# A change to a kernel

A Trainium2 kernel in raw Bass. Each change is traced through the code before it is run; then its result is given, and at the end why.

## The inputs

From the reference program:

~~~python
D_MODEL = 2048
BATCH = 1
SEQ = 256
DEPTH = 1
GRID_W = 64
CTX_LEN = 256
N_MIXERS = 3
N_LAYERS_A = (DEPTH + 2) // N_MIXERS
N_LAYERS_B = (DEPTH + 1) // N_MIXERS
N_LAYERS_C = DEPTH // N_MIXERS
NORM_EPS = 1e-6
ROPE_THETA = 10000.0
SSM_D_INNER = 2 * D_MODEL
SSM_HEAD_DIM = 64
SSM_HEADS = SSM_D_INNER // SSM_HEAD_DIM
SSM_STATE = 128
SSM_GROUPS = 8
SSM_CONV = 3
SSM_CHUNK = 128
SSM_CONV_DIM = SSM_D_INNER + 2 * SSM_GROUPS * SSM_STATE
SSM_IN_DIM = SSM_D_INNER + SSM_CONV_DIM + 2 * SSM_HEADS
HEAD_DIM = 128
WIN_HEADS = D_MODEL // HEAD_DIM
WIN_KV_HEADS = 4
WINDOW = 128
BLOCK = 128
DIFF_HEADS = D_MODEL // (2 * HEAD_DIM)
MOE_GROUPS = 4
MOE_EXPERTS_PER_GROUP = 8
MOE_EXPERTS = MOE_GROUPS * MOE_EXPERTS_PER_GROUP
MOE_TOP_K = 2
MOE_D_FF = D_MODEL // 4
MOE_BLOCK = 128
F32 = jnp.float32
kernel_name = "hybrid_ssd_swa_diffattn_hmoe_dit"
~~~

The reference program's inputs, by name, type and shape:

~~~text
x: float32 [1, 256, 2048]
c: float32 [1, 2048]
ctx: float32 [1, 256, 2048]
c_ctx: float32 [2048]
ada_w: float32 [1, 2048, 12288]
ada_b: float32 [1, 12288]
norm_g: float32 [1, 2, 2048]
ssm_w_in: float32 [1, 2048, 10368]
ssm_conv_w: float32 [1, 3, 6144]
ssm_conv_b: float32 [1, 6144]
ssm_a_log: float32 [1, 2, 64]
ssm_dt_bias: float32 [1, 2, 64]
ssm_d: float32 [1, 64]
ssm_norm_g: float32 [1, 4096]
ssm_w_out: float32 [1, 4096, 2048]
win_w_qkv: float32 [0, 2048, 3072]
win_q_g: float32 [0, 128]
win_k_g: float32 [0, 128]
win_sinks: float32 [0, 16]
win_w_out: float32 [0, 2048, 2048]
diff_w_qkv: float32 [0, 2048, 6144]
diff_q_g: float32 [0, 128]
diff_k_g: float32 [0, 128]
diff_lam: float32 [0, 4, 128]
diff_subln_g: float32 [0, 256]
diff_w_out: float32 [0, 2048, 2048]
moe_w_group: float32 [1, 2048, 4]
moe_b_group: float32 [1, 4]
moe_w_expert: float32 [1, 2048, 32]
moe_b_expert: float32 [1, 32]
moe_w_gate: float32 [1, 32, 2048, 512]
moe_w_up: float32 [1, 32, 2048, 512]
moe_w_down: float32 [1, 32, 512, 2048]
~~~

## The kernel

This version passes the check below. Parts that the changes do not touch are left out, as marked.

~~~python
from contextlib import ExitStack
import numpy as np
import concourse.bass as bass
from concourse import mybir
F32 = mybir.dt.float32
F32R = mybir.dt.float32r
I32 = mybir.dt.int32
U32 = mybir.dt.uint32
ALU = mybir.AluOpType
ACT = mybir.ActivationFunctionType
AX_X = mybir.AxisListType.X
P = 128
EPS = 1e-6
NEG = -1.0e30
CHUNKS = [("B", 0), ("C", 0), ("x", 0), ("z", 0), ("z", 1), ("x", 1), ("z", 2), ("z", 3), ("x", 2), ("x", 3)]
NCH = len(CHUNKS)
CONV_AT = {0: 0, 1: 1, 2: 2, 5: 3, 8: 4, 9: 5}
TURN_AT = {0: 0, 2: 1, 5: 2, 8: 3, 9: 4}
NCONV, NTURN = len(CONV_AT), len(TURN_AT)
TURN_BEFORE = {0: -1, 2: 1, 5: 0, 8: 2, 9: 3}
NADA = 8
ADA_STEP = {0: 0, 1: 1, 2: 2, 3: 3, 5: 4, 6: 5, 7: 6, 8: 7}
LOADS = [("w", 0)] + [t for n in range(NCH - 1) for t in [("w", n + 1)] + ([("a", ADA_STEP[n])] if n in ADA_STEP else [])]
RAW = 3
SLOTS = 64
def build(nc, t):
    D = t["x"].shape[2]
    L = t["x"].shape[1]
    LC = t["ctx"].shape[1]
    T = L + LC
    KC = D // P
    TT = L // P
    DI = t["ssm_norm_g"].shape[1]
    IC = DI // P
    HEADS = t["ssm_d"].shape[1]
    CD = t["ssm_conv_w"].shape[2]
    GN = (CD - DI) // 2
    GROUPS = GN // P
    R = HEADS // GROUPS
    GC = IC // GROUPS
    NG, NE, EPG = t["moe_w_group"].shape[2], t["moe_w_expert"].shape[2], t["moe_w_expert"].shape[2] // t["moe_w_group"].shape[2]
    FF = t["moe_w_gate"].shape[3]
    FC = FF // P
    ROWS = 2 * L
    RPAD = ROWS + SLOTS
# ... lines 46 to 49 left out
    PRE = ADA1 + 1
    assert PRE % RAW == 0 and len(LOADS) % RAW == 0
    OUT0 = PRE + len(LOADS) * GROUPS
    M_OUT = 1 + NCH * GROUPS
    HALF = R // 2
    QW = KC // 4
    NQ = 4
    NT = 2 * NQ + FC
    WC = 3 * P
    w_in = t["ssm_w_in"][0].rearrange("(k p) n -> p k n", p=P)
    ada_w = t["ada_w"][0].rearrange("(k p) n -> p k n", p=P)
    def ada_tile(blk, q):
        return ada_w[:, 4 * q:4 * q + 4, bass.ds(512 * blk, 512)]
# ... lines 63 to 67 left out
    def w_in_at(g, n):
        kind, c = CHUNKS[n]
        return {"z": Z0 + 512 * g + P * c, "x": X0 + 512 * g + P * c, "B": B0 + P * g, "C": C0 + P * g}[kind]
    def conv_col(g, n):
        kind, c = CHUNKS[n]
        return {"x": GC * g + c, "B": IC + g, "C": IC + GROUPS + g}[kind]
    with ExitStack() as ctx:
        def sb(name, shape, dt=F32):
            return ctx.enter_context(nc.sbuf_tensor(name, shape, dt))
        def sem(name):
            return ctx.enter_context(nc.semaphore(name))
        ident = sb("ident", [P, P])
        ones = sb("ones", [P, P])
        tri_up = sb("tri_up", [P, P])
        tri_lo = sb("tri_lo", [P, P])
        pidx = sb("pidx", [P, 1])
        packs = sb("packs", [P, 3, P])
        adab = packs[:, 0, 0:96]
        g0col, g1col = packs[:, 1, 96:112], packs[:, 1, 112:128]
        ngcol = packs[:, 2, 96:128]
# ... lines 88 to 103 left out
        KB = 1024
        base = (nc.sbuf_base + 63) // 64 * 64
        ARENA = 197 * KB
        arena = ctx.enter_context(nc.sbuf_tensor("arena", [P, (ARENA + 64) // 4], F32))
        def at(name, kb, shape, dt=F32):
            size = int(np.prod(shape[1:])) * 4
            assert kb * KB + size <= ARENA, name
            return nc.alloc_sbuf_tensor_at(name, shape, dt, offset=base + int(kb * KB))
# ... lines 112 to 151 left out
        x1 = at("x1", 0, [P, TT, D])
# ... lines 153 to 157 left out
        iota_r = at("iota_r", 194, [P, RPAD])
        strict = at("strict", 193, [P, P])
        iota_e = at("iota_e", 51, [P, NE])
        rt = at("rt", 48, [P, TT, 11, NE])
        pick = at("pick", 186, [P, TT, 3, NE])
        rs = at("rs", 184, [P, 12, NE])
        ridx = at("ridx", 187, [P, TT, 2, 8], U32)
        onehot = at("onehot", 32, [P, TT, ROWS], F32R)
        h2h = at("h2h", 120, [P, TT, D], F32R)
        h2l = at("h2l", 136, [P, TT, D], F32R)
        wonehot = at("wonehot", 36, [P, TT, ROWS])
        oh_tmp = at("oh_tmp", 40, [P, TT, ROWS])
        xgT = at("xgT", 52, [P, KC, RPAD])
        wt = [at(f"wt{j}", kb, [P, D]) for j, kb in enumerate((88, 96, 104, 112, 152, 160, 168, 176, 120, 128, 136, 144))]
        osb = at("osb", 16, [P, 2, 512])
        gate5_b = at("gate5_b", 24, [P, D])
        xe = at("xe", 44, [P, KC, SLOTS])
        gsb = at("gsb", 48, [P, FF])
        gT = at("gT", 184, [P, ROWS // P, L])
        itab = at("itab", 188, [1, 3 * P], I32)
        hdn = at("hdn", 190, [P, FC, SLOTS])
        gtanh = at("gtanh", 191, [P, FC, SLOTS])
        gsil = at("gsil", 192, [P, FC, SLOTS])
        ys = at("ys", 88, [P, ROWS // P, D])
        ctmp = at("ctmp", 128, [P, 2, 512])
        fin = at("fin", 132, [P, 2, 512])
        banks = [ctx.enter_context(nc.psum_tensor(f"bank{i}", [P, 512], F32)) for i in range(8)]
        TURN, CBK, STK = banks[3], banks[4], [banks[5], banks[4]]
        ADAK = banks[2]
        cum_d = nc.dram_tensor("cum_d", (P, L), F32, kind="Internal").ap()
        y_d = nc.dram_tensor("y_d", (DI, L), F32, kind="Internal").ap()
        mod1_d = nc.dram_tensor("mod1_d", (2, NB1 * 512), F32, kind="Internal").ap()
        mod2_d = nc.dram_tensor("mod2_d", (ADA2 // 4, 512), F32, kind="Internal").ap()
        rows_d = nc.dram_tensor("rows_d", (RPAD, 2, D // 2), F32, kind="Internal").ap()
        mod_d = nc.dram_tensor("mod_d", (ADA2, P), F32, kind="Internal").ap()
        s_pack = sem("s_pack")
        s_x = sem("s_x")
# ... lines 195 to 289 left out
        s_tabc = sem("s_tabc")
        s_tabr = sem("s_tabr")
        s_place = sem("s_place")
        s_gTp = sem("s_gTp")
        s_gTv = sem("s_gTv")
        s_rwl = sem("s_rwl")
        s_iota = sem("s_iota")
        s_xg = sem("s_xg")
        s_xgA = sem("s_xgA")
        s_xgV = sem("s_xgV")
        s_tab = sem("s_tab")
        s_v = sem("s_v")
# ... lines 302 to 304 left out
        s_gc = sem("s_gc")
        s_gt = sem("s_gt")
        s_th2 = sem("s_th2")
        s_gs = sem("s_gs")
        s_hd = sem("s_hd")
        s_dn = [sem(f"s_dn{h}") for h in range(2)]
        s_oA = sem("s_oA")
        s_oV = sem("s_oV")
        s_osf = sem("s_osf")
        s_ost = sem("s_ost")
        s_ysl = [sem(f"s_ysl{i}") for i in range(4)]
        s_g5 = sem("s_g5")
        s_fy = sem("s_fy")
        s_f1 = sem("s_f1")
        s_f2 = sem("s_f2")
        s_out = [sem(f"s_out{i}") for i in range(2)]
        block = ctx.enter_context(nc.Block())
        def a_view(slot):
            return raw[:, slot, :].rearrange("p (k n) -> p k n", k=4)
        def w_view(ring, slot):
            return ring[:, slot, :].rearrange("p (k n) -> p k n", k=KC)
        def raw_of(pos):
            return pos % RAW
        def raw_count(idx3, pos):
            return 16 * (idx3 + pos // RAW + 1)
        POS = {x: i for i, x in enumerate(LOADS)}
        def group_raw(g):
            return PRE // RAW + (len(LOADS) // RAW) * g
        @block.sync
        def _(sp):
# ... lines 335 to 375 left out
            def group_loads(g, first=False):
                for pos, (kind, n) in enumerate(LOADS):
                    slot_free(g, pos, first)
                    if kind == "w" and CHUNKS[n] == ("z", 0):
                        src = w_in[:, :, bass.ds(g * 256 + g * 256, P)]
                    elif kind == "w":
                        src = w_in[:, :, bass.ds(w_in_at(g, n), P)]
                    else:
                        src = ada_tile(2 * g + (NB1 + n // 4), n % 4)
                    sp.dma_start(a_view(raw_of(pos)) if kind == "a" else w_view(raw, raw_of(pos)), src).then_inc(s_raw[raw_of(pos)], 16)
# ... lines 386 to 388 left out
            def y_load(g):
                for i in range(2):
                    sp.wait_ge(s_yst[i], 16 * 2 * (g + 1) + 16)
                sp.dma_start(yraw[:, GC * g:GC * g + GC, :],
                             y_d[512 * g:512 * g + 512, :].rearrange("(c p) t -> p c t", p=P)).then_inc(s_yld[g], 16)
# ... lines 394 to 418 left out
            def up_gate(e, j):
                src, q = (w_gate, w_up)[j % 2], j // 2
                sp.dma_start(wt[j][:, :].rearrange("p (c n) -> p c n", c=QW),
                             src[e, :, QW * q:QW * q + QW, :].rearrange("o p c n -> (o p) c n")).then_inc(s_wt[j], 16)
            def down(e, f):
                sp.dma_start(wt[2 * NQ + f][:, :], w_down[e, :, f:f + 1, :].rearrange("o p f n -> (o p) (f n)")
                             ).then_inc(s_wt[2 * NQ + f], 16)
# ... lines 426 to 434 left out
            sp.wait_ge(s_xg, KC)
            for f in range(FC):
                down(slice(0, 1), f)
            sp.dma_start(gate5_b[:, :], mod_d[3 * KC:4 * KC, :].rearrange("a b -> (a b)").partition_broadcast(P)).then_inc(s_g5, 16)
            sp.wait_ge(s_tab, 1)
            nblk = sp.value_load(itab[0:1, 2 * P:2 * P + 1], min_val=2, max_val=P)
            with sp.Fori(1, nblk) as b:
# ... lines 442 to 445 left out
                for f in range(FC):
                    for h in range(2):
                        sp.wait_ge(s_dn[h], b * FC + (f + 1 - FC))
                    down(bass.ds(e, 1), f)
            sp.wait_ge(s_ost, nblk * 32)
            for i in range(4):
                sp.dma_start(ys[:, :, 512 * i:512 * i + 512],
                             rows_d[0:ROWS, i % 2, 512 * (i // 2):512 * (i // 2) + 512].rearrange("(a p) d -> p a d", p=P)
                             ).then_inc(s_ysl[i], 16)
            for q in range(4 * TT):
                nb, tt = q // TT, q % TT
                sp.wait_ge(s_f2, q + 1)
                sp.dma_start(t["out"][0, tt * P:(tt + 1) * P, nb * 512:nb * 512 + 512], fin[:, q % 2, :]).then_inc(s_out[q % 2], 16)
            for i in range(2):
                sp.wait_ge(s_out[i], 16 * 2 * TT)
        @block.gpsimd
        def _(pool):
            pool.memset(ident[:, :], 0.0).then_inc(s_const, 1)
            pool.memset(ones[:, :], 1.0).then_inc(s_const, 1)
            pool.iota(pidx[:, :], pattern=[[0, 1]], base=0, channel_multiplier=1,
                      allow_small_or_imprecise_dtypes=True).then_inc(s_const, 1)
            pool.wait_ge(s_const, 3)
            pool.affine_select(out=ident[:, :], in_=ident[:, :], compare_op=ALU.not_equal, fill=1.0, base=0,
# ... lines 469 to 479 left out
            def load_bc(s, hf):
                for d in range(2):
                    src = cum_d[bass.ds(R * s + (d * HEADS + HALF * hf), HALF), :].rearrange("a b -> (a b)").partition_broadcast(P)
                    dst = bc[:, d * HALF:(d + 1) * HALF, :].rearrange("p a b -> p (a b)")
                    pool.dma_start(dst, src).then_inc(s_bc, 16)
            def group_io(s):
                pool.wait_ge(s_seg, 2 * s + 1)
                pool.wait_ge(s_ebc, 2 * s + 1)
                load_bc(s, 1)
                for c in range(GC):
                    pool.wait_ge(s_fin2, GC * s + c + 1)
                    pool.dma_start(y_d[bass.ds(512 * s + P * c, P), :], ybuf[:, c % 2, :]).then_inc(s_yst[c % 2], 16)
# ... lines 492 to 515 left out
            pool.iota(iota_r[:, :], pattern=[[1, RPAD]], base=0, channel_multiplier=0,
                      allow_small_or_imprecise_dtypes=True).then_inc(s_iota, 1)
            pool.iota(iota_e[:, :], pattern=[[1, NE]], base=0, channel_multiplier=0,
                      allow_small_or_imprecise_dtypes=True).then_inc(s_iota, 1)
            pool.affine_select(out=strict[:, :], in_=ones[:, :], compare_op=ALU.is_gt, fill=0.0, base=0,
                               pattern=[[1, P]], channel_multiplier=-1).then_inc(s_iota, 1)
            pool.memset(xgT[:, :, ROWS:RPAD], 0.0).then_inc(s_iota, 1)
            pool.wait_ge(s_tab, 1)
            nblk = pool.value_load(itab[0:1, 2 * P:2 * P + 1], min_val=2, max_val=P)
            pool.sem_inc(s_osf, 1)
            with pool.Fori(0, nblk) as b:
                start = pool.value_load(itab[0:1, bass.ds(b + P, 1)], min_val=0, max_val=ROWS)
                pool.wait_ge(s_oA, b + 2)
                pool.wait_ge(s_oV, b + 2)
                for h in range(2):
                    pool.dma_start(rows_d[bass.ds(start, SLOTS), h:h + 1, :].rearrange("s h n -> s (h n)"),
                                   osb[SLOTS * h:SLOTS * h + SLOTS, :, :].rearrange("s c n -> s (c n)")).then_inc(s_ost, 16)
                pool.wait_ge(s_ost, b * 32 + 32)
                pool.sem_inc(s_osf, 1)
        @block.scalar
        def _(act):
            act.wait_ge(s_pk, 1)
# ... lines 538 to 546 left out
            for tt in range(4):
                act.activation(xrows[:, tt, :], xrows[:, tt, :], ACT.Copy, scale=rstd[:, tt:tt + 1]).then_inc(s_xn, 1)
            for blk in range(NB1):
                act.wait_ge(s_a1e, blk + 1)
# ... lines 551 to 556 left out
            def conv_hi(g, n):
                m = NCH * g + (n + 1)
                pos = POS[("w", n)]
                act.wait_ge(s_raw[raw_of(pos)], raw_count(group_raw(g), pos))
                if not (isinstance(g, int) and g == 0 and n == 0):
                    act.wait_ge(s_win, m - 1)
                act.activation(whi[:, (n + 1) % 2, :], raw[:, raw_of(pos), :], ACT.Copy).then_inc(s_hi, 1)
# ... lines 564 to 576 left out
            def tanh_of(g, n):
                w = T if CHUNKS[n][0] in "Bx" else L
                act.wait_ge(s_drain, NCH * g + (n + 1))
                act.activation(th[:, n % 2, 0:w], cv[:, n % 2, 0:w], ACT.Tanh).then_inc(s_th, 1)
            def turn_store(g, n):
                i = TURN_AT[n]
                act.wait_ge(s_T, NTURN * g + (i + 1))
                if n == 0:
                    act.activation(btok[:, :, :], TURN[:, 0:2 * P].rearrange("p (t n) -> p t n", t=2), ACT.Copy).then_inc(s_Tev, 1)
                else:
                    c = CHUNKS[n][1]
                    act.activation(xtok[:, :, P * c:P * c + P], TURN[:, :].rearrange("p (t n) -> p t n", t=4), ACT.Copy).then_inc(s_Tev, 1)
            def decays(s, hf):
                i = 2 * s + (hf + 1)
                act.wait_ge(s_seg, i)
                act.activation(wts[:, :, :], wts[:, :, :], ACT.Exp).then_inc(s_expw, 1)
                act.wait_ge(s_bc, 32 * i)
                if hf == 1:
                    act.wait_ge(s_y, GC * s + 2)
                act.activation(ce[:, :, :], bc[:, :, :], ACT.Exp).then_inc(s_ebc, 1)
# ... lines 597 to 632 left out
            def ada_row(g, j):
                act.wait_ge(s_asum, 2 * g + (j + 1))
                act.activation(arow[0:1, :], ADAK[0:1, :], ACT.Copy).then_inc(s_adaev, 1)
                act.wait_ge(s_adaev, 2 * g + (j + 1))
                act.dma_start(mod2_d[bass.ds(2 * g + j, 1), :], arow[0:1, :]).then_inc(s_ads, 16)
# ... lines 638 to 662 left out
            for tt in range(TT):
                act.activation(h2h[:, tt, :], h2[:, tt, :], ACT.Copy).then_inc(s_h2h, 1)
            for tt in range(TT):
                act.wait_ge(s_gmax, tt + 1)
# ... lines 667 to 671 left out
            for k in range(1, KC, 2):
                act.wait_ge(s_xg, k + 1)
                act.activation(xgT[:, k, 0:ROWS], banks[4 + k % 4][:, :], ACT.Copy).then_inc(s_xgA, 1)
            act.wait_ge(s_tab, 1)
            nblk = act.value_load(itab[0:1, 2 * P:2 * P + 1], min_val=2, max_val=P)
            act.sem_inc(s_oA, 1)
            with act.Fori(0, nblk) as b:
                for h in range(2):
                    act.wait_ge(s_gu[h], b * NQ + NQ)
                act.activation(gsb[:, :], banks[0][:, :], ACT.Copy).then_inc(s_gc, 1)
                act.wait_ge(s_gt, b + 1)
                act.activation(gtanh[:, :, :], banks[2][:, :].rearrange("p (f h n) -> p f h n", f=FC, h=2)[:, :, 0, :],
                               ACT.Tanh, scale=0.5).then_inc(s_th2, 1)
                for h in range(2):
                    act.wait_ge(s_dn[h], b * FC + FC)
                act.wait_ge(s_osf, b + 1)
                act.activation(osb[:, 0, :], banks[4][:, :], ACT.Copy).then_inc(s_oA, 1)
        @block.vector
        def _(dve):
            chained = [0]
            def ch(ins):
                chained[0] += 1
                ins.then_inc(s_v, 1)
                dve.wait_ge(s_v, chained[0])
# ... lines 696 to 728 left out
            def lo(m, slot, raw_tile, free=True):
                dve.wait_ge(s_hi, m + 1)
                if free:
                    dve.wait_ge(s_win, m - 1)
                dve.tensor_tensor(wlo[:, slot, :], raw_tile, whi[:, slot, :].bitcast(F32), ALU.subtract).then_inc(s_lo, 1)
            def conv_lo(g, n):
                lo(NCH * g + (n + 1), (n + 1) % 2, raw[:, raw_of(POS[("w", n)]), :],
                   free=not (isinstance(g, int) and g == 0 and n == 0))
            lo(0, 0, raw[:, ADA1 % RAW, :], free=False)
            conv_lo(0, 0)
            X, E, U, LN, SP_, LA, CUM, WX = range(8)
# ... lines 740 to 788 left out
            def skip_term(g, n):
                c = CHUNKS[n][1]
                dve.wait_ge(s_prod, NCH * g + (n + 1))
                dve.tensor_scalar(dx[:, c, :], slx[:, n % 2, 0:L], dcol[:, bass.ds(GC * g + c, 1)], None, ALU.mult).then_inc(s_dx, 1)
# ... lines 793 to 808 left out
            def weights(s, hf):
                i = 2 * s + (hf + 1)
                dve.wait_ge(s_expw, i)
                dve.wait_ge(s_cbm, s + 1)
                for d in range(2):
                    w = wts[:, d * HALF:(d + 1) * HALF, :]
                    last = dve.tensor_tensor(w, w, cbm[:, d:d + 1, :].broadcast_to([P, HALF, WC]), ALU.mult)
                last.then_inc(s_wts, 1)
                dve.wait_ge(s_ebc, i)
                dve.wait_ge(s_ct2, s + 1)
                dve.tensor_tensor(ce[:, :, :], ce[:, :, :], cT2[:, :].unsqueeze(1).broadcast_to([P, R, L]), ALU.mult).then_inc(s_ce, 1)
            def scaled_x(s):
                dve.wait_ge(s_Tev, NTURN * s + NTURN)
                dve.wait_ge(s_tg, s + 1)
                def by(k, d):
                    return tokg[:, k:k + 2, d, :].unsqueeze(3).broadcast_to([P, 2, R, 64])
                def heads(v):
                    return v.rearrange("p t (r e) -> p t r e", r=R)
                lat, con = heads(xtok[:, 0:2, :]), heads(xtok[:, 2:4, :])
                dve.tensor_tensor(heads(xdtf[:, :, :]), lat, by(0, 0), ALU.mult)
                dve.tensor_tensor(heads(xwf[:, :, :]), con, by(4, 0), ALU.mult)
                dve.tensor_tensor(lat, lat, by(0, 1), ALU.mult)
                dve.tensor_tensor(con, con, by(4, 1), ALU.mult).then_inc(s_xd, 1)
            def finish(s, c):
                dve.wait_ge(s_y, GC * s + (c + 1))
                dve.wait_ge(s_dx, GC * s + (c + 1))
                dve.wait_ge(s_yst[c % 2], 32 * s + (16 * (c // 2) + 16))
                dve.tensor_tensor(ybuf[:, c % 2, :], banks[6 + c % 2][:, 0:L], dx[:, c, :], ALU.add).then_inc(s_fin1, 1)
                dve.wait_ge(s_fin1, GC * s + (c + 1))
                dve.tensor_tensor(ybuf[:, c % 2, :], ybuf[:, c % 2, :], zs[:, c, :], ALU.mult).then_inc(s_fin2, 1)
            def masked(g):
                dve.wait_ge(s_cb, g + 1)
                c0, c1 = CBK[:, 0:L], CBK[:, L:2 * L]
                dve.tensor_tensor(cbm[:, 0, 0:P], c0[:, 0:P], tri_up[:, :], ALU.mult)
                dve.tensor_copy(cbm[:, 0, P:2 * P], c0[:, P:L])
                dve.tensor_tensor(cbm[:, 0, 2 * P:WC], c1[:, P:L], tri_up[:, :], ALU.mult)
                dve.tensor_tensor(cbm[:, 1, 0:P], c0[:, 0:P], tri_lo[:, :], ALU.mult)
                dve.tensor_copy(cbm[:, 1, P:2 * P], c1[:, 0:P])
                dve.tensor_tensor(cbm[:, 1, 2 * P:WC], c1[:, P:L], tri_lo[:, :], ALU.mult).then_inc(s_cbm, 1)
# ... lines 848 to 1002 left out
            for tt in range(TT):
                dve.wait_ge(s_h2h, tt + 1)
                dve.tensor_tensor(h2l[:, tt, :], h2[:, tt, :], h2h[:, tt, :].bitcast(F32), ALU.subtract).then_inc(s_h2, 1)
            CNT, START, NB, BEND, BBEG, OH, OFF, COL, T0 = range(9)
            dve.wait_ge(s_rank, 1)
            ch(dve.memset(rs[:, T0, :], 1.0))
            ch(dve.tensor_copy(rs[:, CNT, :], banks[2][:, 0:NE]))
# ... lines 1010 to 1018 left out
            ch(dve.scalar_tensor_tensor(rs[:, OH, :], rs[:, BEND, :], pidx[:, 0:1], rs[:, OH, :], ALU.is_gt, ALU.mult))
            ch(dve.scalar_tensor_tensor(rs[:, OFF, :], rs[:, BBEG, :], -float(SLOTS), rs[:, START, :], ALU.mult, ALU.add))
            ch(dve.tensor_tensor(rs[:, OFF, :], rs[:, OFF, :], rs[:, OH, :], ALU.mult))
            ch(dve.tensor_tensor(rs[:, OH, :], rs[:, OH, :], iota_e[:, :], ALU.mult))
            ch(dve.tensor_reduce(rs[:, COL, 0:1], rs[:, OH, :], AX_X, ALU.add))
            ch(dve.tensor_reduce(rs[:, COL, 3:4], rs[:, OFF, :], AX_X, ALU.add))
            ch(dve.scalar_tensor_tensor(rs[:, COL, 1:2], pidx[:, 0:1], float(SLOTS), rs[:, COL, 3:4], ALU.mult, ALU.add))
            ch(dve.tensor_scalar(rs[:, COL, 1:2], rs[:, COL, 1:2], float(ROWS), None, ALU.min))
            dve.tensor_copy(rs[:, COL, 2:3], rs[:, BEND, NE - 1:NE]).then_inc(s_tabc, 1)
            dve.wait_ge(s_tabr, 1)
            dve.tensor_copy(itab[0:1, :], banks[3][0:1, 0:3 * P]).then_inc(s_tab, 1)
            for tt in range(TT):
                ch(dve.tensor_tensor(rt[:, tt, 7, :], rs[:, START, :], banks[2][:, NE * (tt + 1):NE * (tt + 2)], ALU.add))
# ... lines 1032 to 1035 left out
                dve.scalar_tensor_tensor(onehot[:, tt, :], iota_r[:, 0:ROWS], rt[:, tt, 6, 9:10], onehot[:, tt, :].bitcast(F32),
                                         ALU.is_equal, ALU.add).then_inc(s_place, 1)
            for tt in range(TT):
                dve.wait_ge(s_gexp, tt + 1)
                dve.wait_ge(s_eexp, tt + 1)
                r = rt[:, tt, 3, 10:11]
                ch(dve.scalar_tensor_tensor(rt[:, tt, 10, 0:1], r, 1.0, rt[:, tt, 3, 8:9], ALU.add, ALU.mult))
                ch(dve.reciprocal(rt[:, tt, 10, 1:2], rt[:, tt, 10, 0:1]))
                ch(dve.tensor_tensor(rt[:, tt, 10, 2:3], rt[:, tt, 10, 1:2], r, ALU.mult))
                ch(dve.tensor_scalar(wonehot[:, tt, :], iota_r[:, 0:ROWS], rt[:, tt, 6, 8:9], rt[:, tt, 10, 1:2], ALU.is_equal, ALU.mult))
                ch(dve.tensor_scalar(oh_tmp[:, tt, :], iota_r[:, 0:ROWS], rt[:, tt, 6, 9:10], rt[:, tt, 10, 2:3], ALU.is_equal, ALU.mult))
                dve.tensor_tensor(wonehot[:, tt, :], wonehot[:, tt, :], oh_tmp[:, tt, :], ALU.add).then_inc(s_place, 1)
            for k in range(0, KC, 2):
                dve.wait_ge(s_xg, k + 1)
                dve.tensor_copy(xgT[:, k, 0:ROWS], banks[4 + k % 4][:, :]).then_inc(s_xgV, 1)
            for q in range(2):
                dve.wait_ge(s_gTp, q + 1)
                dve.tensor_copy(gT[:, 2 * q:2 * q + 2, :].rearrange("p a b -> p (a b)"), banks[q][:, :]).then_inc(s_gTv, 1)
            dve.wait_ge(s_xgA, KC // 2)
            dve.wait_ge(s_xgV, KC // 2)
            dve.wait_ge(s_iota, 4)
            dve.wait_ge(s_tab, 1)
            nblk = dve.value_load(itab[0:1, 2 * P:2 * P + 1], min_val=2, max_val=P)
            start0 = dve.value_load(itab[0:1, P:P + 1], min_val=0, max_val=ROWS)
            def rows_of(start):
                dve.tensor_copy(xe[:, :, :], xgT[:, :, bass.ds(start, SLOTS)]).then_inc(s_xe, 1)
            rows_of(start0)
            dve.sem_inc(s_oV, 1)
            with dve.Fori(0, nblk) as b:
                after = dve.value_load(itab[0:1, bass.ds(b + (P + 1), 1)], min_val=0, max_val=ROWS)
                both = banks[2][:, :].rearrange("p (f h n) -> p f h n", f=FC, h=2)
                dve.wait_ge(s_th2, b + 1)
                dve.scalar_tensor_tensor(gsil[:, :, :], gtanh[:, :, :], 1.0, both[:, :, 0, :], ALU.add, ALU.mult).then_inc(s_gs, 1)
                dve.wait_ge(s_gs, b + 1)
                dve.scalar_tensor_tensor(hdn[:, :, :], gsil[:, :, :], 0.5, both[:, :, 1, :], ALU.mult, ALU.mult).then_inc(s_hd, 1)
                for h in range(2):
                    dve.wait_ge(s_gu[h], b * NQ + NQ)
                rows_of(after)
                for h in range(2):
                    dve.wait_ge(s_dn[h], b * FC + FC)
                dve.wait_ge(s_osf, b + 1)
                dve.tensor_copy(osb[:, 1, :], banks[5][:, :]).then_inc(s_oV, 1)
            dve.wait_ge(s_g5, 16)
            for q in range(4 * TT):
                nb, tt = slice(q // TT * 512, q // TT * 512 + 512), q % TT
                dve.wait_ge(s_fy, q + 1)
                dve.tensor_tensor(ctmp[:, q % 2, :], banks[q % 4][:, :], gate5_b[:, nb], ALU.mult).then_inc(s_f1, 1)
                dve.wait_ge(s_f1, q + 1)
                if q >= 2:
                    dve.wait_ge(s_out[q % 2], 16 * (q // 2))
                dve.tensor_tensor(fin[:, q % 2, :], ctmp[:, q % 2, :], x1[:, tt, nb], ALU.add).then_inc(s_f2, 1)
        @block.tensor
        def _(pe):
            pe.wait_ge(s_const, 6)
# ... lines 1090 to 1113 left out
            def project(bank, slot, width, inc, k_wait=None):
                wh, wl = w_view(whi, slot), w_view(wlo, slot)
                for k in range(KC):
                    if k_wait:
                        pe.wait_ge(s_hl, k + 1)
                    pe.matmul(bank[:, 0:width], wh[:, k, :], hTh[:, k, 0:width], start=(k == 0), stop=False)
                    pe.matmul(bank[:, 0:width], wh[:, k, :], hTl[:, k, 0:width], start=False, stop=False)
                    last = pe.matmul(bank[:, 0:width], wl[:, k, :], hTh[:, k, 0:width], start=False, stop=(k == KC - 1))
                last.then_inc(inc, 1)
# ... lines 1123 to 1131 left out
            def turn(g, n):
                i = NTURN * g + TURN_AT[n]
                pe.wait_ge(s_prod, NCH * g + (n + 1))
                if not (isinstance(g, int) and g == 0 and n == 0):
                    pe.wait_ge(s_Tev, i)
                if n == 0:
                    tiles = [(0, L), (1, L + P)]
                else:
                    tiles = [(q, P * q) for q in range(4)]
                for q, a in tiles:
                    last = pe.transpose(TURN[:, P * q:P * q + P], slx[:, n % 2, a:a + P], ident[:, :])
                last.then_inc(s_T, 1)
            def states(s):
                pe.wait_ge(s_xd, s + 1)
                pe.wait_ge(s_cbm, s + 1)
                for d in range(2):
                    for j in range(2):
                        rhs = xwf[:, j, :] if d == 0 else xtok[:, 2 + j, :]
                        last = pe.matmul(STK[d][:, :], btok[:, j, :], rhs, start=(j == 0), stop=(j == 1))
                last.then_inc(s_st, 1)
# ... lines 1152 to 1171 left out
            def c_times_b(g):
                pe.wait_ge(s_bT, g + 1)
                pe.wait_ge(s_prod, NCH * g + 2)
                if not (isinstance(g, int) and g == 0):
                    pe.wait_ge(s_stev, g)
                for j in range(2):
                    last = pe.matmul(CBK[:, L * j:L * j + L], bT[:, P * j:P * j + P], cT[:, :], start=True, stop=True)
                last.then_inc(s_cb, 1)
# ... lines 1180 to 1261 left out
            last.then_inc(s_tabr, 1)
            pe.wait_ge(s_place, TT)
            pe.wait_ge(s_h2, 2 * TT)
            for k in range(KC):
                if k >= 4:
                    pe.wait_ge(s_xgV if k % 2 == 0 else s_xgA, (k - 4) // 2 + 1)
                for tt in range(TT):
                    pe.matmul(banks[4 + k % 4][:, :], h2h[:, tt, k:D:KC], onehot[:, tt, :], start=(tt == 0), stop=False)
                    last = pe.matmul(banks[4 + k % 4][:, :], h2l[:, tt, k:D:KC], onehot[:, tt, :], start=False, stop=(tt == TT - 1))
                last.then_inc(s_xg, 1)
            pe.wait_ge(s_place, 2 * TT)
            for q in range(2):
                for i in range(2):
                    for tt in range(TT):
                        last = pe.transpose(banks[q][:, 256 * i + P * tt:256 * i + P * tt + P],
                                            wonehot[:, tt, P * (2 * q + i):P * (2 * q + i) + P], ident[:, :])
                last.then_inc(s_gTp, 1)
            pe.wait_ge(s_gTv, 2)
            pe.wait_ge(s_tab, 1)
            nblk = pe.value_load(itab[0:1, 2 * P:2 * P + 1], min_val=2, max_val=P)
            with pe.Fori(0, nblk) as b:
                pe.wait_ge(s_xe, b + 1)
                for q in range(NQ):
                    pe.wait_ge(s_wt[2 * q], b * 16 + 16)
# ... lines 1286 to 1290 left out
                                             start=(k == 0), stop=(k == KC - 1))
                            if i == QW - 1:
                                last.then_inc(s_gu[h], 1)
                pe.wait_ge(s_gc, b + 1)
                for f in range(FC):
                    last = pe.transpose(banks[2][:, P * f:P * f + P], gsb[:, P * f:P * f + P], ident[:, :])
                last.then_inc(s_gt, 1)
                pe.wait_ge(s_hd, b + 1)
                pe.wait_ge(s_oA, b + 1)
                pe.wait_ge(s_oV, b + 1)
                for f in range(FC):
                    pe.wait_ge(s_wt[2 * NQ + f], b * 16 + 16)
                    for nb in range(4):
                        h = nb % 2
                        last = pe.matmul(banks[4 + nb // 2][SLOTS * h:SLOTS * h + SLOTS, :], hdn[:, f, :], wt[2 * NQ + f][:, 512 * nb:512 * nb + 512],
                                         start=(f == 0), stop=(f == FC - 1))
                        if nb >= 2:
                            last.then_inc(s_dn[h], 1)
            for q in range(4 * TT):
                nb, tt = q // TT, q % TT
                if tt == 0:
                    pe.wait_ge(s_ysl[nb], 16)
                if q >= 4:
                    pe.wait_ge(s_f1, q - 3)
                for i in range(ROWS // P):
                    last = pe.matmul(banks[q % 4][:, :], gT[:, i, P * tt:P * tt + P], ys[:, i, 512 * nb:512 * nb + 512],
                                     start=(i == 0), stop=(i == ROWS // P - 1))
                last.then_inc(s_fy, 1)
_USED = ["x", "c", "ctx", "c_ctx", "ada_w", "ada_b", "norm_g", "ssm_w_in", "ssm_conv_w", "ssm_conv_b", "ssm_a_log",
         "ssm_dt_bias", "ssm_d", "ssm_norm_g", "ssm_w_out", "moe_w_group", "moe_b_group", "moe_w_expert", "moe_b_expert",
         "moe_w_gate", "moe_w_up", "moe_w_down"]
def kernel(**inputs):
# ... lines 1323 to 1328 left out
    for name in _USED:
        a = _np.ascontiguousarray(inputs[name])
        arrays[f"in_{name}"] = a
        t[name] = nc.dram_tensor(f"in_{name}", a.shape, _mybir.dt.from_np(a.dtype), kind="ExternalInput").ap()
    shape = _np.shape(inputs["x"])
    t["out"] = nc.dram_tensor("out_0", shape, _mybir.dt.float32, kind="ExternalOutput").ap()
# ... lines 1335 to 1338 left out
~~~

## The check

Each version is built for the chip and then run in the instruction-level simulator with its race detector on. The run must end, and the outputs must be finite and agree with the reference within bounds. A version can fail by a data race, a semaphore race, a deadlock, NaN or inf, wrong values, a read of memory that it has not written, or a refusal by the build. The simulator fills memory that was never written with NaN and refuses most reads of bytes that still belong to an earlier tile. The race detector takes semaphore waits and drains, with what follows from them, as order. Queue order serves between TensorE's matmuls and transposes, except in the row-tile case below; on another engine it does not order a compute instruction's write after an earlier compute instruction's read, whatever the distance. It also counts as data races, when nothing orders them, two engines on one PSUM bank and 32-partition quadrant, reads included; two matmuls from different row tiles of one tiling mode into one bank and quadrant; and two Pool instructions in which different Q7 cores both read or both write the same 16 partitions, the cores being counted from each operand's start partition. A wait on an engine's compute instruction covers its earlier compute instructions. Most reads of SBUF or PSUM bytes last written under another tensor's name are refused, padding included.

## Change 1, to the kernel above

~~~diff
--- before.py
+++ after.py
@@ -81,6 +81,7 @@
         tri_up = sb("tri_up", [P, P])
         tri_lo = sb("tri_lo", [P, P])
         pidx = sb("pidx", [P, 1])
+        pslot = sb("pslot", [P, 2])
         packs = sb("packs", [P, 3, P])
         adab = packs[:, 0, 0:96]
         g0col, g1col = packs[:, 1, 96:112], packs[:, 1, 112:128]
@@ -165,22 +166,22 @@
         onehot = at("onehot", 32, [P, TT, ROWS], F32R)
         h2h = at("h2h", 120, [P, TT, D], F32R)
         h2l = at("h2l", 136, [P, TT, D], F32R)
-        wonehot = at("wonehot", 36, [P, TT, ROWS])
-        oh_tmp = at("oh_tmp", 40, [P, TT, ROWS])
+        tokdiag = at("tokdiag", 36, [P, TT, 4, P])
+        tokrow = at("tokrow", 40, [P, 4, L])
         xgT = at("xgT", 52, [P, KC, RPAD])
         wt = [at(f"wt{j}", kb, [P, D]) for j, kb in enumerate((88, 96, 104, 112, 152, 160, 168, 176, 120, 128, 136, 144))]
         osb = at("osb", 16, [P, 2, 512])
-        gate5_b = at("gate5_b", 24, [P, D])
+        gate5_h = at("gate5_h", 24, [P, 2, 512])
         xe = at("xe", 44, [P, KC, SLOTS])
-        gsb = at("gsb", 48, [P, FF])
-        gT = at("gT", 184, [P, ROWS // P, L])
+        gsb = at("gsb", 28, [P, FF])
+        gTb = at("gTb", 184, [P, L])
+        wpair = at("wpair", 185, [P, 2, L])
+        slot = at("slot", 193.5, [P, P])
         itab = at("itab", 188, [1, 3 * P], I32)
         hdn = at("hdn", 190, [P, FC, SLOTS])
+        blkdiag = at("blkdiag", 191, [P, 2, P])
         gtanh = at("gtanh", 191, [P, FC, SLOTS])
         gsil = at("gsil", 192, [P, FC, SLOTS])
-        ys = at("ys", 88, [P, ROWS // P, D])
-        ctmp = at("ctmp", 128, [P, 2, 512])
-        fin = at("fin", 132, [P, 2, 512])
         banks = [ctx.enter_context(nc.psum_tensor(f"bank{i}", [P, 512], F32)) for i in range(8)]
         TURN, CBK, STK = banks[3], banks[4], [banks[5], banks[4]]
         ADAK = banks[2]
@@ -188,7 +189,6 @@
         y_d = nc.dram_tensor("y_d", (DI, L), F32, kind="Internal").ap()
         mod1_d = nc.dram_tensor("mod1_d", (2, NB1 * 512), F32, kind="Internal").ap()
         mod2_d = nc.dram_tensor("mod2_d", (ADA2 // 4, 512), F32, kind="Internal").ap()
-        rows_d = nc.dram_tensor("rows_d", (RPAD, 2, D // 2), F32, kind="Internal").ap()
         mod_d = nc.dram_tensor("mod_d", (ADA2, P), F32, kind="Internal").ap()
         s_pack = sem("s_pack")
         s_x = sem("s_x")
@@ -290,8 +290,6 @@
         s_tabc = sem("s_tabc")
         s_tabr = sem("s_tabr")
         s_place = sem("s_place")
-        s_gTp = sem("s_gTp")
-        s_gTv = sem("s_gTv")
         s_rwl = sem("s_rwl")
         s_iota = sem("s_iota")
         s_xg = sem("s_xg")
@@ -308,15 +306,13 @@
         s_gs = sem("s_gs")
         s_hd = sem("s_hd")
         s_dn = [sem(f"s_dn{h}") for h in range(2)]
-        s_oA = sem("s_oA")
-        s_oV = sem("s_oV")
-        s_osf = sem("s_osf")
-        s_ost = sem("s_ost")
-        s_ysl = [sem(f"s_ysl{i}") for i in range(4)]
+        s_diag = sem("s_diag")
+        s_tbl = sem("s_tbl")
+        s_osb = sem("s_osb")
+        s_gTb = sem("s_gTb")
+        s_cm = [sem(f"s_cm{h}") for h in range(2)]
+        s_acc2 = sem("s_acc2")
         s_g5 = sem("s_g5")
-        s_fy = sem("s_fy")
-        s_f1 = sem("s_f1")
-        s_f2 = sem("s_f2")
         s_out = [sem(f"s_out{i}") for i in range(2)]
         block = ctx.enter_context(nc.Block())
         def a_view(slot):
@@ -435,7 +431,9 @@
             sp.wait_ge(s_xg, KC)
             for f in range(FC):
                 down(slice(0, 1), f)
-            sp.dma_start(gate5_b[:, :], mod_d[3 * KC:4 * KC, :].rearrange("a b -> (a b)").partition_broadcast(P)).then_inc(s_g5, 16)
+            for h in range(2):
+                sp.dma_start(gate5_h[SLOTS * h:SLOTS * h + SLOTS, :, :],
+                             mod_d[3 * KC:4 * KC, :].rearrange("(c h a) p -> h c (a p)", c=2, h=2)[h].partition_broadcast(SLOTS)).then_inc(s_g5, 16)
             sp.wait_ge(s_tab, 1)
             nblk = sp.value_load(itab[0:1, 2 * P:2 * P + 1], min_val=2, max_val=P)
             with sp.Fori(1, nblk) as b:
@@ -447,15 +445,10 @@
                     for h in range(2):
                         sp.wait_ge(s_dn[h], b * FC + (f + 1 - FC))
                     down(bass.ds(e, 1), f)
-            sp.wait_ge(s_ost, nblk * 32)
-            for i in range(4):
-                sp.dma_start(ys[:, :, 512 * i:512 * i + 512],
-                             rows_d[0:ROWS, i % 2, 512 * (i // 2):512 * (i // 2) + 512].rearrange("(a p) d -> p a d", p=P)
-                             ).then_inc(s_ysl[i], 16)
             for q in range(4 * TT):
-                nb, tt = q // TT, q % TT
-                sp.wait_ge(s_f2, q + 1)
-                sp.dma_start(t["out"][0, tt * P:(tt + 1) * P, nb * 512:nb * 512 + 512], fin[:, q % 2, :]).then_inc(s_out[q % 2], 16)
+                nb, tt = q % 4, q // 4
+                sp.wait_ge(s_acc2, nblk * (4 * TT) + (4 + q + 1))
+                sp.dma_start(t["out"][0, tt * P:(tt + 1) * P, nb * 512:nb * 512 + 512], x1[:, tt, nb * 512:nb * 512 + 512]).then_inc(s_out[q % 2], 16)
             for i in range(2):
                 sp.wait_ge(s_out[i], 16 * 2 * TT)
         @block.gpsimd
@@ -520,18 +513,6 @@
             pool.affine_select(out=strict[:, :], in_=ones[:, :], compare_op=ALU.is_gt, fill=0.0, base=0,
                                pattern=[[1, P]], channel_multiplier=-1).then_inc(s_iota, 1)
             pool.memset(xgT[:, :, ROWS:RPAD], 0.0).then_inc(s_iota, 1)
-            pool.wait_ge(s_tab, 1)
-            nblk = pool.value_load(itab[0:1, 2 * P:2 * P + 1], min_val=2, max_val=P)
-            pool.sem_inc(s_osf, 1)
-            with pool.Fori(0, nblk) as b:
-                start = pool.value_load(itab[0:1, bass.ds(b + P, 1)], min_val=0, max_val=ROWS)
-                pool.wait_ge(s_oA, b + 2)
-                pool.wait_ge(s_oV, b + 2)
-                for h in range(2):
-                    pool.dma_start(rows_d[bass.ds(start, SLOTS), h:h + 1, :].rearrange("s h n -> s (h n)"),
-                                   osb[SLOTS * h:SLOTS * h + SLOTS, :, :].rearrange("s c n -> s (c n)")).then_inc(s_ost, 16)
-                pool.wait_ge(s_ost, b * 32 + 32)
-                pool.sem_inc(s_osf, 1)
         @block.scalar
         def _(act):
             act.wait_ge(s_pk, 1)
@@ -674,18 +655,16 @@
                 act.activation(xgT[:, k, 0:ROWS], banks[4 + k % 4][:, :], ACT.Copy).then_inc(s_xgA, 1)
             act.wait_ge(s_tab, 1)
             nblk = act.value_load(itab[0:1, 2 * P:2 * P + 1], min_val=2, max_val=P)
-            act.sem_inc(s_oA, 1)
-            with act.Fori(0, nblk) as b:
+            def expert(b):
                 for h in range(2):
                     act.wait_ge(s_gu[h], b * NQ + NQ)
                 act.activation(gsb[:, :], banks[0][:, :], ACT.Copy).then_inc(s_gc, 1)
                 act.wait_ge(s_gt, b + 1)
                 act.activation(gtanh[:, :, :], banks[2][:, :].rearrange("p (f h n) -> p f h n", f=FC, h=2)[:, :, 0, :],
                                ACT.Tanh, scale=0.5).then_inc(s_th2, 1)
-                for h in range(2):
-                    act.wait_ge(s_dn[h], b * FC + FC)
-                act.wait_ge(s_osf, b + 1)
-                act.activation(osb[:, 0, :], banks[4][:, :], ACT.Copy).then_inc(s_oA, 1)
+            expert(0)
+            with act.Fori(1, nblk) as b:
+                expert(b)
         @block.vector
         def _(dve):
             chained = [0]
@@ -1003,7 +982,7 @@
             for tt in range(TT):
                 dve.wait_ge(s_h2h, tt + 1)
                 dve.tensor_tensor(h2l[:, tt, :], h2[:, tt, :], h2h[:, tt, :].bitcast(F32), ALU.subtract).then_inc(s_h2, 1)
-            CNT, START, NB, BEND, BBEG, OH, OFF, COL, T0 = range(9)
+            CNT, START, NB, BEND, BBEG, OH, OFF, COL, T0, LAST = range(10)
             dve.wait_ge(s_rank, 1)
             ch(dve.memset(rs[:, T0, :], 1.0))
             ch(dve.tensor_copy(rs[:, CNT, :], banks[2][:, 0:NE]))
@@ -1019,9 +998,12 @@
             ch(dve.scalar_tensor_tensor(rs[:, OH, :], rs[:, BEND, :], pidx[:, 0:1], rs[:, OH, :], ALU.is_gt, ALU.mult))
             ch(dve.scalar_tensor_tensor(rs[:, OFF, :], rs[:, BBEG, :], -float(SLOTS), rs[:, START, :], ALU.mult, ALU.add))
             ch(dve.tensor_tensor(rs[:, OFF, :], rs[:, OFF, :], rs[:, OH, :], ALU.mult))
+            ch(dve.tensor_tensor(rs[:, LAST, :], rs[:, START, :], rs[:, CNT, :], ALU.add))
+            ch(dve.tensor_tensor(rs[:, LAST, :], rs[:, LAST, :], rs[:, OH, :], ALU.mult))
             ch(dve.tensor_tensor(rs[:, OH, :], rs[:, OH, :], iota_e[:, :], ALU.mult))
             ch(dve.tensor_reduce(rs[:, COL, 0:1], rs[:, OH, :], AX_X, ALU.add))
             ch(dve.tensor_reduce(rs[:, COL, 3:4], rs[:, OFF, :], AX_X, ALU.add))
+            ch(dve.tensor_reduce(rs[:, COL, 4:5], rs[:, LAST, :], AX_X, ALU.add))
             ch(dve.scalar_tensor_tensor(rs[:, COL, 1:2], pidx[:, 0:1], float(SLOTS), rs[:, COL, 3:4], ALU.mult, ALU.add))
             ch(dve.tensor_scalar(rs[:, COL, 1:2], rs[:, COL, 1:2], float(ROWS), None, ALU.min))
             dve.tensor_copy(rs[:, COL, 2:3], rs[:, BEND, NE - 1:NE]).then_inc(s_tabc, 1)
@@ -1042,15 +1024,9 @@
                 ch(dve.scalar_tensor_tensor(rt[:, tt, 10, 0:1], r, 1.0, rt[:, tt, 3, 8:9], ALU.add, ALU.mult))
                 ch(dve.reciprocal(rt[:, tt, 10, 1:2], rt[:, tt, 10, 0:1]))
                 ch(dve.tensor_tensor(rt[:, tt, 10, 2:3], rt[:, tt, 10, 1:2], r, ALU.mult))
-                ch(dve.tensor_scalar(wonehot[:, tt, :], iota_r[:, 0:ROWS], rt[:, tt, 6, 8:9], rt[:, tt, 10, 1:2], ALU.is_equal, ALU.mult))
-                ch(dve.tensor_scalar(oh_tmp[:, tt, :], iota_r[:, 0:ROWS], rt[:, tt, 6, 9:10], rt[:, tt, 10, 2:3], ALU.is_equal, ALU.mult))
-                dve.tensor_tensor(wonehot[:, tt, :], wonehot[:, tt, :], oh_tmp[:, tt, :], ALU.add).then_inc(s_place, 1)
             for k in range(0, KC, 2):
                 dve.wait_ge(s_xg, k + 1)
                 dve.tensor_copy(xgT[:, k, 0:ROWS], banks[4 + k % 4][:, :]).then_inc(s_xgV, 1)
-            for q in range(2):
-                dve.wait_ge(s_gTp, q + 1)
-                dve.tensor_copy(gT[:, 2 * q:2 * q + 2, :].rearrange("p a b -> p (a b)"), banks[q][:, :]).then_inc(s_gTv, 1)
             dve.wait_ge(s_xgA, KC // 2)
             dve.wait_ge(s_xgV, KC // 2)
             dve.wait_ge(s_iota, 4)
@@ -1060,30 +1036,59 @@
             def rows_of(start):
                 dve.tensor_copy(xe[:, :, :], xgT[:, :, bass.ds(start, SLOTS)]).then_inc(s_xe, 1)
             rows_of(start0)
-            dve.sem_inc(s_oV, 1)
-            with dve.Fori(0, nblk) as b:
+            for tt in range(TT):
+                for i, v in enumerate((rt[:, tt, 6, 8:9], rt[:, tt, 6, 9:10], rt[:, tt, 10, 1:2], rt[:, tt, 10, 2:3])):
+                    ch(dve.tensor_scalar(tokdiag[:, tt, i, :], ident[:, :], v, None, ALU.mult))
+            ch(dve.tensor_scalar(blkdiag[:, 0, :], ident[:, :], rs[:, COL, 1:2], None, ALU.mult))
+            dve.tensor_scalar(blkdiag[:, 1, :], ident[:, :], rs[:, COL, 4:5], None, ALU.mult).then_inc(s_diag, 1)
+            ch(dve.tensor_scalar(pslot[:, 0:1], pidx[:, 0:1], float(SLOTS), None, ALU.is_ge))
+            ch(dve.scalar_tensor_tensor(pslot[:, 1:2], pslot[:, 0:1], -float(SLOTS), pidx[:, 0:1], ALU.mult, ALU.add))
+            def tables():
+                dve.wait_ge(s_tbl, 1)
+                for tt in range(TT):
+                    ch(dve.tensor_copy(tokrow[:, :, P * tt:P * tt + P], banks[(1, 3)[tt]][:, :].rearrange("p (i n) -> p i n", i=4)))
+                ch(dve.tensor_scalar(slot[:, :], banks[6][:, 0:P], pslot[:, 1:2], None, ALU.add))
+                ch(dve.tensor_tensor(wpair[:, 0, 0:P], slot[:, :], banks[6][:, P:2 * P], ALU.is_lt))
+                ch(dve.scalar_tensor_tensor(slot[:, :], slot[:, :], 1.0, wpair[:, 0, 0:P], ALU.add, ALU.mult))
+                ch(dve.tensor_scalar(slot[:, :], slot[:, :], -1.0, None, ALU.add))
+            def add_rows(b, tt):
+                for nb in range(4):
+                    cols = slice(512 * nb, 512 * nb + 512)
+                    dve.wait_ge(s_cm[nb % 2], b * (2 * TT) + (2 * tt + nb // 2 + 1))
+                    dve.tensor_tensor(x1[:, tt, cols], x1[:, tt, cols], banks[(1, 3, 6, 7)[nb]][:, :], ALU.add).then_inc(s_acc2, 1)
+            def expert(b):
+                both = banks[2][:, :].rearrange("p (f h n) -> p f h n", f=FC, h=2)
+                first = isinstance(b, int)
                 after = dve.value_load(itab[0:1, bass.ds(b + (P + 1), 1)], min_val=0, max_val=ROWS)
-                both = banks[2][:, :].rearrange("p (f h n) -> p f h n", f=FC, h=2)
+                if not first:
+                    add_rows(b, 0)
                 dve.wait_ge(s_th2, b + 1)
                 dve.scalar_tensor_tensor(gsil[:, :, :], gtanh[:, :, :], 1.0, both[:, :, 0, :], ALU.add, ALU.mult).then_inc(s_gs, 1)
                 dve.wait_ge(s_gs, b + 1)
                 dve.scalar_tensor_tensor(hdn[:, :, :], gsil[:, :, :], 0.5, both[:, :, 1, :], ALU.mult, ALU.mult).then_inc(s_hd, 1)
+                if first:
+                    tables()
+                else:
+                    add_rows(b, 1)
                 for h in range(2):
                     dve.wait_ge(s_gu[h], b * NQ + NQ)
                 rows_of(after)
+                dve.scalar_tensor_tensor(wpair[:, :, :], tokrow[:, 0:2, :], slot[:, bass.ds(b, 1)], tokrow[:, 2:4, :],
+                                         ALU.is_equal, ALU.mult).then_inc(s_gTb, 1)
+                dve.wait_ge(s_gTb, 2 * b + 1)
+                dve.tensor_tensor(gTb[:, :], wpair[:, 0, :], wpair[:, 1, :], ALU.add).then_inc(s_gTb, 1)
                 for h in range(2):
                     dve.wait_ge(s_dn[h], b * FC + FC)
-                dve.wait_ge(s_osf, b + 1)
-                dve.tensor_copy(osb[:, 1, :], banks[5][:, :]).then_inc(s_oV, 1)
-            dve.wait_ge(s_g5, 16)
-            for q in range(4 * TT):
-                nb, tt = slice(q // TT * 512, q // TT * 512 + 512), q % TT
-                dve.wait_ge(s_fy, q + 1)
-                dve.tensor_tensor(ctmp[:, q % 2, :], banks[q % 4][:, :], gate5_b[:, nb], ALU.mult).then_inc(s_f1, 1)
-                dve.wait_ge(s_f1, q + 1)
-                if q >= 2:
-                    dve.wait_ge(s_out[q % 2], 16 * (q // 2))
-                dve.tensor_tensor(fin[:, q % 2, :], ctmp[:, q % 2, :], x1[:, tt, nb], ALU.add).then_inc(s_f2, 1)
+                if first:
+                    dve.wait_ge(s_g5, 32)
+                for c in range(2):
+                    dve.tensor_tensor(osb[:, c, :], banks[4 + c][:, :], gate5_h[:, c, :], ALU.mult).then_inc(s_osb, 1)
+            dve.sem_inc(s_acc2, 12)
+            expert(0)
+            with dve.Fori(1, nblk) as b:
+                expert(b)
+            add_rows(nblk, 0)
+            add_rows(nblk, 1)
         @block.tensor
         def _(pe):
             pe.wait_ge(s_const, 6)
@@ -1269,17 +1274,18 @@
                     pe.matmul(banks[4 + k % 4][:, :], h2h[:, tt, k:D:KC], onehot[:, tt, :], start=(tt == 0), stop=False)
                     last = pe.matmul(banks[4 + k % 4][:, :], h2l[:, tt, k:D:KC], onehot[:, tt, :], start=False, stop=(tt == TT - 1))
                 last.then_inc(s_xg, 1)
-            pe.wait_ge(s_place, 2 * TT)
-            for q in range(2):
-                for i in range(2):
-                    for tt in range(TT):
-                        last = pe.transpose(banks[q][:, 256 * i + P * tt:256 * i + P * tt + P],
-                                            wonehot[:, tt, P * (2 * q + i):P * (2 * q + i) + P], ident[:, :])
-                last.then_inc(s_gTp, 1)
-            pe.wait_ge(s_gTv, 2)
             pe.wait_ge(s_tab, 1)
             nblk = pe.value_load(itab[0:1, 2 * P:2 * P + 1], min_val=2, max_val=P)
-            with pe.Fori(0, nblk) as b:
+            def combine(b, tt):
+                pe.wait_ge(s_gTb, b * 2)
+                pe.wait_ge(s_osb, b * 2)
+                for nb in range(4):
+                    rows = slice(SLOTS * (nb % 2), SLOTS * (nb % 2) + SLOTS)
+                    pe.wait_ge(s_acc2, b * (4 * TT) + (4 * tt + nb + 1))
+                    pe.matmul(banks[(1, 3, 6, 7)[nb]][:, :], gTb[rows, P * tt:P * tt + P], osb[rows, nb // 2, :],
+                              start=True, stop=True).then_inc(s_cm[nb % 2], 1)
+            def expert(b):
+                first = isinstance(b, int)
                 pe.wait_ge(s_xe, b + 1)
                 for q in range(NQ):
                     pe.wait_ge(s_wt[2 * q], b * 16 + 16)
@@ -1291,13 +1297,22 @@
                                              start=(k == 0), stop=(k == KC - 1))
                             if i == QW - 1:
                                 last.then_inc(s_gu[h], 1)
+                if first:
+                    pe.wait_ge(s_diag, 1)
+                    for tt in range(TT):
+                        pe.matmul(banks[(1, 3)[tt]][:, :], ones[:, :], tokdiag[:, tt, :, :].rearrange("p i n -> p (i n)"), start=True, stop=True)
+                    pe.matmul(banks[6][:, 0:2 * P], ones[:, :], blkdiag[:, :, :].rearrange("p i n -> p (i n)"), start=True, stop=True).then_inc(s_tbl, 1)
+                else:
+                    combine(b, 0)
                 pe.wait_ge(s_gc, b + 1)
                 for f in range(FC):
                     last = pe.transpose(banks[2][:, P * f:P * f + P], gsb[:, P * f:P * f + P], ident[:, :])
                 last.then_inc(s_gt, 1)
+                if not first:
+                    combine(b, 1)
                 pe.wait_ge(s_hd, b + 1)
-                pe.wait_ge(s_oA, b + 1)
-                pe.wait_ge(s_oV, b + 1)
+                if not first:
+                    pe.wait_ge(s_osb, b * 2)
                 for f in range(FC):
                     pe.wait_ge(s_wt[2 * NQ + f], b * 16 + 16)
                     for nb in range(4):
@@ -1306,16 +1321,13 @@
                                          start=(f == 0), stop=(f == FC - 1))
                         if nb >= 2:
                             last.then_inc(s_dn[h], 1)
-            for q in range(4 * TT):
-                nb, tt = q // TT, q % TT
-                if tt == 0:
-                    pe.wait_ge(s_ysl[nb], 16)
-                if q >= 4:
-                    pe.wait_ge(s_f1, q - 3)
-                for i in range(ROWS // P):
-                    last = pe.matmul(banks[q % 4][:, :], gT[:, i, P * tt:P * tt + P], ys[:, i, 512 * nb:512 * nb + 512],
-                                     start=(i == 0), stop=(i == ROWS // P - 1))
-                last.then_inc(s_fy, 1)
+            for h in range(2):
+                pe.sem_inc(s_cm[h], 2 * TT)
+            expert(0)
+            with pe.Fori(1, nblk) as b:
+                expert(b)
+            for tt in range(TT):
+                combine(nblk, tt)
 _USED = ["x", "c", "ctx", "c_ctx", "ada_w", "ada_b", "norm_g", "ssm_w_in", "ssm_conv_w", "ssm_conv_b", "ssm_a_log",
          "ssm_dt_bias", "ssm_d", "ssm_norm_g", "ssm_w_out", "moe_w_group", "moe_b_group", "moe_w_expert", "moe_b_expert",
          "moe_w_gate", "moe_w_up", "moe_w_down"]
~~~

### Trace

1. Diff, hunk by hunk.
 - New `pslot` [P,2].
 - `wonehot`/`oh_tmp` become `tokdiag` (36 KB) and `tokrow` (40). `gate5_b` becomes `gate5_h` (24) and `gsb` moves 48→28. `gT` goes, and `gTb` (184), `wpair` (185), `slot` (193.5) and `blkdiag` (191) arrive. `ys`, `ctmp`, `fin`, `rows_d` go.
 - Semaphores: 13 removed, 7 added (`s_diag s_tbl s_osb s_gTb s_cm[2] s_acc2`).
 - SP: two `gate5_h` loads; outputs leave from `x1`.
 - Pool: the row-store loop goes.
 - ACT: `expert(0)` is peeled and its `osb` copy goes.
 - DVE: `LAST` row and column 4 of `COL`; tables, `add_rows`, gated `osb`.
 - PE: final gather replaced by `combine`, in banks 1, 3, 6, 7; table matmuls in 1, 3, 6.

2. Layout in KB: `x1` 0–16, `osb` 16–20, `gate5_h` 24–28, `gsb` 28–30, `onehot` 32–36, `tokdiag` 36–40, `tokrow` 40–44, `xe` 44–48, `rt` 48–50.75, `xgT` 52–88, weights 88–184. Then `gTb` 184–185, `wpair` 185–187, `itab` 188–189.5, `hdn` 190–191, `blkdiag`/`gtanh` 191–192, `gsil` 192–193, `strict` 193–193.5, `slot` 193.5–194, `iota_r` 194–196.25. Live overlaps are `rs` (184–185.5) with `gTb`/`wpair`, and `blkdiag` with `gtanh`. `pslot` adds 8 bytes per partition; growth is small.

3. Is `rs` destroyed before its last read? `COL` is row 7, the last 128 bytes below 185 KB. Both `blkdiag` multiplies read it. The second has only `.then_inc(s_diag, 1)`, but the following `ch(...)` on `pslot` waits on a later DVE instruction, which covers it. The first write to `wpair` is in `tables()`, the first to `gTb` after that. PE's table transport of `COL` precedes `s_tabr`, which DVE awaited. Closed.

4. Does ACT write `gtanh` over `blkdiag` while PE still reads? PE issues the bank 6 matmul, then the transposes with `last.then_inc(s_gt, 1)`. ACT writes after `act.wait_ge(s_gt, b + 1)`, which covers PE's earlier matmul. `blkdiag` is not read again. Closed.

5. Table values. `ones` times a diagonal broadcasts each column's scalar to all partitions. `tokrow[:, i, 128*tt+n]` thus gets the two row positions and two weights of token n. Bank 6 gets `start_b` and `end_b`. `pslot[:,1]` is p for p<64 and p−64 above. For p=70, start=128, end=133: slot=134, mask 0, (134+1)*0−1 = −1. For p=66: 130, mask 1, slot 130. A position never equals −1, so foreign rows weigh 0.
 `LAST = START + CNT`, multiplied by `OH` before `OH` is multiplied by `iota_e`, so it is the expert's end row. Whether `CNT` survives lines 1010 to 1018 is left out; its name and `NB` being separate fit that, but no printed line shows it. Row 9 lies inside the 12 rows of `rs`, and column 4 is written before the `s_tabc` increment.

6. Expert output layout. Down writes `banks[4 + nb//2][64*h:...]`, h = nb%2. `gate5_h[64h.., c]` comes from `(c h a) p -> h c (a p)`: row 8c+4h+a, hence columns 512*(2c+h). `combine` reads `osb[rows, nb//2]` with the same h. All three agree. Gating `osb` before the token weighting is the same product as gating the sum. Both loads count to 32 and DVE awaits 32.

7. `s_acc2` by hand. It starts at 12. `combine(1,0)` waits 9..12: met at once. `add_rows(1,0)` brings 13..16, and `combine(1,1)` waits 13..16. `add_rows(1,1)` brings 17..20, and `combine(2,0)` waits 17..20. For nblk=10: before the tail the count is 12+72=84, and SP's first wait is 80+5=85, the last 92; the tail adds 8, reaching 92. Output q uses tt=q//4, nb=q%4, the order of `add_rows`. Each `s_out` receives four DMAs, 64.

8. `s_cm[h]` starts at 4. `add_rows(1,0)` nb=0 waits 4+0+0+1=5 and nb=2 waits 6. `combine(1,0)` delivers 5 and 6 on `s_cm[0]`, and nb 1 and 3 do so on `s_cm[1]`. tt=1 waits 7 and 8; block 2 waits 9. Each semaphore belongs to one row tile, so completion across tiles is not assumed. No wait can be met by the starting credit plus a wrong increment.

9. Row tiles: nb 0 and 2 use partitions 0–63, nb 1 and 3 use 64–127. In `combine` banks 1 and 6 only see the first, 3 and 7 only the second, so its two row tiles never share a bank in this mode. The full-row table matmuls on 1, 3, 6 are read in `tables()` before the `s_gTb` count of 2 that `combine(1,0)` requires. The Trainium skill accepts operands starting at 0/32/64/96 and tiles of independent row groups.

10. Are banks free at block 0, with `s_place` 2*TT, `s_gTv`, `s_oA` and `s_oV` gone? PE begins with `pe.wait_ge(s_xe, b + 1)`. DVE's `rows_of(start0)` follows its waits on `s_xgA`, `s_xgV`, `s_tab`, `s_gexp` and `s_eexp`, so the last readers of banks 2 to 7 are included. Readers of bank 1 in the routing lines are not printed in full, but the DVE chain stands before `s_diag` too. Later blocks: down into 4 and 5 waits `s_osb >= 2b`, after DVE's reads. Closed.

11. WAR on `gTb`, `wpair`, `osb`. In block b≥1 DVE has passed all eight `s_cm` waits of `combine(b,·)` before it rewrites `gTb` or `osb`, so PE's reads are over. The old `wpair` read lies before `s_gTb = 2b`, which PE awaited before the combine that DVE awaits. In block 0 the `slot` steps are chained before `wpair` is rewritten.

12. `x1` read-modify-write: the `add_rows(b,tt)` wait on `s_cm` follows a combine that awaited a later `s_acc2` count than the b−1 addition to that slice. DVE's successive adds are thereby ordered despite the skill's warning about same-engine reads after writes.

13. Is there a cycle? Block b: PE gate/up, `combine(b,0)`, then transposes after `s_gc`, `combine(b,1)` after `add_rows(b,0)`, then `s_hd`. DVE: `add_rows(b,0)`, `s_th2`, `hdn`, `add_rows(b,1)`, then `rows_of`, `gTb`, `s_dn`, `osb`. Neither waits on a later step of the other. Block 0: PE needs `s_diag`, issued before `expert(0)`; DVE's `s_tbl` wait stands after `hdn`, and PE issues the tables before the transposes. No cycle.

14. `gsb` at 28: ACT writes after `s_gu`, which follows PE's `s_h2` wait. The occupant before lies in left-out lines; the old gate load used those bytes from `s_xg = KC`, earlier than this write. DVE operands: one PSUM input each at most, all starting at partition 0. `ident` and `ones` come from Pool, reached through PE's `s_const` wait. `pslot` and `slot` are written in full before use.

15. No fault is found in the printed lines. The riskiest new access is the `gTb` rewrite under `combine`, closed by `dve.wait_ge(s_cm[nb % 2], ...)` in `add_rows(b, 1)`. Remaining doubt is left-out routing code (`CNT`) and builder acceptance of 64-row fp32 tiles. The forecast is a pass.

Verdict before the run: it passes the check (chance of passing: 85 in 100).

### Result

The version passed the check. It also gave the right result on a Trainium2 chip.

## Why change 1 passed

A near version failed with a data race:

~~~text
RaceCondition: Single-core race (core 0)
WRITE(gsb_123) without proper synchronization with prior op READ(rt_98) which is DVE instruction #1349, but this WRITE is only synchronized with DVE instructions through #1348.
Prior Instruction I-3437 : DVE TensorScalarPtr out=[dt.float32@tokdiag_105_set:[[1024, 128], [1, 128]]] in=[dt.float32@ident_set:[[128, 128], [1, 128]], dt.float32@rt_98_set+200:[[704, 128], [1, 1]]] op0=AluOpType.mult reverse0=False op1=AluOpType.bypass reverse1=False apply_transpose=False is_tensor_scalar_addr=False is_scalar_tensor_tensor=False is_tensor_tensor_scan=False negate_second_output=False  update:S[s_v]++1
[cut]
~~~

From that version to this one:

~~~diff
--- before.py
+++ after.py
@@ -174,5 +174,5 @@
         gate5_h = at("gate5_h", 24, [P, 2, 512])
         xe = at("xe", 44, [P, KC, SLOTS])
-        gsb = at("gsb", 48, [P, FF])
+        gsb = at("gsb", 28, [P, FF])
         gTb = at("gTb", 184, [P, L])
         wpair = at("wpair", 185, [P, 2, L])
~~~

The fragile place is `gsb` at 28. The change moves the last reads of `rt` later: the `tokdiag` multiplies by `rt[:, tt, 6, 8:9]` and its companions stand after `rows_of(start0)`. That copy raises `s_xe`, PE starts gate/up on it, and ACT copies into `gsb` after `s_gu`. So the `gsb` write is ordered only behind DVE work up to `rows_of(start0)`; `s_diag` is awaited by PE after gate/up, and ACT does not wait on it there.

With `gsb` at 48 it covered 48 to 50 KB, inside `rt` (48 to 50.75). The message fits: `rt_98` +200 is element 6*32+8, the first multiply, DVE #1349, while the write is synchronized through #1348, likely `rows_of(start0)`. Only the four tt=0 reads lie in those 2 KB; the tt=1 reads begin at byte 2208.

In the earlier kernel `gsb` also sat at 48, but the `wonehot`/`oh_tmp` reads of `rt` came before `rows_of(start0)`, so `s_xe` and `s_gu` covered them. At 28 `gsb` uses bytes freed by shrinking the old 24 to 32 `gate5_b` to `gate5_h` (24 to 28). The rule, that one engine's write needs a wait covering another engine's earlier read, comes from the message and the code.

The trace in hindsight. The forecast was right. Step 13 (no cycle) with steps 7, 8, 11 and 12 carries the semaphore argument, and their counts recompute. The trace never asked why `gsb` left 48: step 2 lists `rt` at 48–50.75 and step 14 checks only who held 28 before, so the late `rt` reads beside ACT's write went untested. Step 2 also omits `pick` (186 to 186.75) under `wpair` (185 to 187). Step 5 rested on left-out lines for `CNT`, step 10 for bank 1 readers, step 14 for the occupant at 28. The pass settles those for the check, along with 64-row fp32 tiles being accepted.

To carry over. When a change moves reads of a buffer past the instruction whose increment releases another engine, check every buffer placed on the same bytes that this engine then writes, and find a wait covering the moved reads or separate addresses.
